# Reordering the branch-output transposes, gate sigmoids and readiness waits between the delta phase and the FFN down projection

A Trainium2 kernel in raw Bass, reviewed for correctness before it was run.

## The reference

~~~python
import math
import jax, jax.numpy as jnp
from jax import lax
import numpy as np
D_MODEL = 1024
BATCH = 1
SEQ = 2048
DEPTH = 1
DEC_BATCH = 8
DEC_SEQ = 4
PAST_LEN = 8192
PAGE_SIZE = 128
N_META = 16
EPS = 1e-6
HEAD_DIM = 64
N_HEADS_A = D_MODEL // 2 // HEAD_DIM
N_KV_HEADS = N_HEADS_A // 4
GROUP = N_HEADS_A // N_KV_HEADS
WINDOW = 128
BLOCK = 128
ROPE_THETA = 10000.0
SWA_CACHE = min(WINDOW, PAST_LEN)
DK = 128
DV = 128
N_HEADS_B = D_MODEL // 2 // DV
CONV_W = 4
CHUNK = 64
D_FF = -(-8 * D_MODEL // (3 * 256)) * 256
Q_A = N_HEADS_A * HEAD_DIM
KV_A = N_KV_HEADS * HEAD_DIM
QK_B = N_HEADS_B * DK
V_B = N_HEADS_B * DV
CONV_DIM = 2 * QK_B + V_B
IN_SIZES = (Q_A, KV_A, KV_A, CONV_DIM, V_B, N_HEADS_B, N_HEADS_B, 2 * D_MODEL)
IN_DIM = sum(IN_SIZES)
kernel_name = 'hybrid_swa_sink_gated_deltanet_step'
def _rms_norm(x, w):
    xf = x.astype(jnp.float32)
    y = xf * lax.rsqrt(jnp.mean(xf * xf, axis=-1, keepdims=True) + EPS)
    return (y * w.astype(jnp.float32)).astype(x.dtype)
def _gated_rms_norm(o, z, w):
    of = o.astype(jnp.float32)
    y = of * lax.rsqrt(jnp.mean(of * of, axis=-1, keepdims=True) + EPS) * w.astype(jnp.float32)
    return (y * jax.nn.silu(z.astype(jnp.float32))).astype(z.dtype)
def _l2norm(x):
    return x * lax.rsqrt(jnp.sum(x * x, axis=-1, keepdims=True) + EPS)
def _rope(x, pos):
    half = HEAD_DIM // 2
    inv = ROPE_THETA ** (-jnp.arange(half, dtype=jnp.float32) / half)
    ang = pos.astype(jnp.float32)[:, None] * inv[None, :]
    cos = jnp.cos(ang)[None, :, None, :]
    sin = jnp.sin(ang)[None, :, None, :]
    xf = x.astype(jnp.float32)
    x1, x2 = xf[..., :half], xf[..., half:]
    return jnp.concatenate([x1 * cos - x2 * sin, x2 * cos + x1 * sin], axis=-1).astype(x.dtype)
def _sink_softmax(s, sinks, mask):
    sk = sinks.astype(jnp.float32).reshape(N_KV_HEADS, GROUP, 1, 1)
    s = jnp.where(mask, s, -jnp.inf)
    m = jnp.maximum(jnp.max(s, axis=-1, keepdims=True), sk)
    p = jnp.exp(s - m)
    return p / (jnp.sum(p, axis=-1, keepdims=True) + jnp.exp(sk - m))
def _swa_prompt(q, k, v, sinks):
    B, T = q.shape[:2]
    nb = -(-T // BLOCK)
    pad = ((0, 0), (0, nb * BLOCK - T), (0, 0), (0, 0))
    qb = jnp.pad(q, pad).reshape(B, nb, BLOCK, N_KV_HEADS, GROUP, HEAD_DIM)
    kb = jnp.pad(k, pad).reshape(B, nb, BLOCK, N_KV_HEADS, HEAD_DIM)
    vb = jnp.pad(v, pad).reshape(B, nb, BLOCK, N_KV_HEADS, HEAD_DIM)
    def band(x):
        prev = jnp.concatenate([jnp.zeros_like(x[:, :1]), x[:, :-1]], axis=1)
        return jnp.concatenate([prev, x], axis=2)
    kband, vband = band(kb), band(vb)
    qi = jnp.arange(BLOCK)[:, None]
    kj = jnp.arange(2 * BLOCK)[None, :]
    rel = qi + BLOCK - kj
    in_win = (rel >= 0) & (rel <= WINDOW)
    first = jnp.arange(nb)[:, None, None] == 0
    mask = in_win[None] & ~(first & (kj < BLOCK)[None])
    s = jnp.einsum('bnqkgd,bnskd->bnkgqs', qb, kband, preferred_element_type=jnp.float32) * (HEAD_DIM ** -0.5)
    p = _sink_softmax(s, sinks, mask[None, :, None, None])
    o = jnp.einsum('bnkgqs,bnskd->bnqkgd', p.astype(v.dtype), vband)
    return o.reshape(B, nb * BLOCK, Q_A)[:, :T]
def _swa_sample(q, k, v, k_past, v_past, sinks):
    B, L = q.shape[:2]
    kc = jnp.concatenate([k_past.astype(k.dtype), k], axis=1)
    vc = jnp.concatenate([v_past.astype(v.dtype), v], axis=1)
    qg = q.reshape(B, L, N_KV_HEADS, GROUP, HEAD_DIM)
    qi = jnp.arange(L)[:, None]
    kj = jnp.arange(SWA_CACHE + L)[None, :]
    rel = qi + SWA_CACHE - kj
    mask = (rel >= 0) & (rel <= WINDOW)
    s = jnp.einsum('bqkgd,bskd->bkgqs', qg, kc, preferred_element_type=jnp.float32) * (HEAD_DIM ** -0.5)
    p = _sink_softmax(s, sinks, mask)
    o = jnp.einsum('bkgqs,bskd->bqkgd', p.astype(v.dtype), vc).reshape(B, L, Q_A)
    return o, kc[:, -SWA_CACHE:], vc[:, -SWA_CACHE:]
def _short_conv(u, past, w):
    T = u.shape[1]
    up = jnp.concatenate([past.astype(u.dtype), u], axis=1)
    y = up[:, 0:T] * w[0]
    for i in range(1, CONV_W):
        y = y + up[:, i:i + T] * w[i]
    return jax.nn.silu(y), up[:, T:]
def _gated_delta_chunk(S, q, k, v, g, beta):
    L = q.shape[2]
    gc = jnp.cumsum(g, axis=-1)
    incl = jnp.tril(jnp.ones((L, L), dtype=bool))
    strict = jnp.tril(jnp.ones((L, L), dtype=bool), -1)
    diff = gc[..., :, None] - gc[..., None, :]
    decay = jnp.where(incl, jnp.exp(jnp.where(incl, diff, 0.0)), 0.0)
    kk = jnp.einsum('bhid,bhjd->bhij', k, k)
    a_mat = jnp.where(strict, beta[..., :, None] * decay * kk, 0.0) + jnp.eye(L, dtype=jnp.float32)
    eg = jnp.exp(gc)
    rhs = beta[..., None] * (v - eg[..., None] * jnp.einsum('bhid,bhde->bhie', k, S))
    u = lax.linalg.triangular_solve(a_mat, rhs, left_side=True, lower=True, unit_diagonal=True)
    qk = jnp.einsum('bhid,bhjd->bhij', q, k) * decay
    o = eg[..., None] * jnp.einsum('bhid,bhde->bhie', q, S) + jnp.einsum('bhij,bhje->bhie', qk, u)
    w_last = jnp.exp(gc[..., -1:] - gc)
    S_new = jnp.exp(gc[..., -1])[..., None, None] * S + jnp.einsum('bhjd,bhj,bhje->bhde', k, w_last, u)
    return S_new, o
def _delta_prompt(S0, q, k, v, g, beta):
    m = N_META
    S, o_meta = _gated_delta_chunk(S0, q[:, :, :m], k[:, :, :m], v[:, :, :m], g[:, :, :m], beta[:, :, :m])
    def to_chunks(x):
        x = x[:, :, m:]
        B, H, T = x.shape[:3]
        x = x.reshape((B, H, T // CHUNK, CHUNK) + x.shape[3:])
        return jnp.moveaxis(x, 2, 0)
    xs = (to_chunks(q), to_chunks(k), to_chunks(v), to_chunks(g), to_chunks(beta))
    S, o = lax.scan(lambda c, t: _gated_delta_chunk(c, *t), S, xs)
    o = jnp.moveaxis(o, 0, 2)
    o = o.reshape(o.shape[0], o.shape[1], -1, DV)
    return S, jnp.concatenate([o_meta, o], axis=2)
def _layer(h, pos, k_past, v_past, s0, conv_past, w, prompt):
    (norm_mix, w_in, conv_w, a_log, dt_bias, sinks, gdn_norm,
     w_oa, w_ob, w_out, norm_ffn, w_gate, w_up, w_down) = w
    B, T, _ = h.shape
    xn = _rms_norm(h, norm_mix)
    split_idx = np.cumsum(IN_SIZES)[:-1].tolist()
    qa, ka, va, qkv_b, z, a, b, gate_logits = jnp.split(xn @ w_in, split_idx, axis=-1)
    qa = _rope(qa.reshape(B, T, N_HEADS_A, HEAD_DIM), pos)
    ka = _rope(ka.reshape(B, T, N_KV_HEADS, HEAD_DIM), pos)
    va = va.reshape(B, T, N_KV_HEADS, HEAD_DIM)
    if prompt:
        oa = _swa_prompt(qa, ka, va, sinks)
        k_state, v_state = ka[:, -SWA_CACHE:], va[:, -SWA_CACHE:]
    else:
        oa, k_state, v_state = _swa_sample(qa, ka, va, k_past, v_past, sinks)
    cb, conv_state = _short_conv(qkv_b, conv_past, conv_w)
    qb, kb, vb = jnp.split(cb, [QK_B, 2 * QK_B], axis=-1)
    def heads(x, d):
        return jnp.swapaxes(x.reshape(B, T, N_HEADS_B, d), 1, 2).astype(jnp.float32)
    qb = _l2norm(heads(qb, DK)) * (DK ** -0.5)
    kb = _l2norm(heads(kb, DK))
    vb = heads(vb, DV)
    beta = jnp.swapaxes(jax.nn.sigmoid(b.astype(jnp.float32)), 1, 2)
    g = jnp.swapaxes(-jnp.exp(a_log.astype(jnp.float32))
                     * jax.nn.softplus(a.astype(jnp.float32) + dt_bias.astype(jnp.float32)), 1, 2)
    if prompt:
        s_new, ob = _delta_prompt(s0.astype(jnp.float32), qb, kb, vb, g, beta)
    else:
        s_new, ob = _gated_delta_chunk(s0.astype(jnp.float32), qb, kb, vb, g, beta)
    ob = jnp.swapaxes(ob, 1, 2).astype(h.dtype)
    ob = _gated_rms_norm(ob, z.reshape(B, T, N_HEADS_B, DV), gdn_norm).reshape(B, T, V_B)
    ga, gb = jnp.split(jax.nn.sigmoid(gate_logits), 2, axis=-1)
    h = h + (ga * (oa @ w_oa) + gb * (ob @ w_ob)) @ w_out
    hn = _rms_norm(h, norm_ffn)
    h = h + (jax.nn.silu(hn @ w_gate) * (hn @ w_up)) @ w_down
    return h, k_state, v_state, s_new.astype(h.dtype), conv_state
def setup_inputs(seed: int = 0) -> dict:
    key = jax.random.key(seed)
    ks = jax.random.split(key, 24)
    f32 = jnp.float32
    def nrm(k, shape, scale):
        return jax.random.normal(k, shape, f32) * scale
    dt = jnp.exp(jax.random.uniform(ks[11], (DEPTH, N_HEADS_B), f32, math.log(1e-3), math.log(1e-1)))
    return {
        'x_prompt': nrm(ks[0], (BATCH, SEQ, D_MODEL), 1.0),
        'x_sample': nrm(ks[1], (DEC_BATCH, DEC_SEQ, D_MODEL), 1.0),
        'cache_swa_k': nrm(ks[2], (DEPTH, DEC_BATCH, SWA_CACHE, N_KV_HEADS, HEAD_DIM), 1.0),
        'cache_swa_v': nrm(ks[3], (DEPTH, DEC_BATCH, SWA_CACHE, N_KV_HEADS, HEAD_DIM), 1.0),
        'state_delta': nrm(ks[4], (DEPTH, DEC_BATCH, N_HEADS_B, DK, DV), 0.1),
        'state_conv': nrm(ks[5], (DEPTH, DEC_BATCH, CONV_W - 1, CONV_DIM), 1.0),
        'meta_tokens': nrm(ks[6], (N_META, D_MODEL), 1.0),
        'norm_mix': 1.0 + nrm(ks[7], (DEPTH, D_MODEL), 0.02),
        'w_in': nrm(ks[8], (DEPTH, D_MODEL, IN_DIM), D_MODEL ** -0.5),
        'conv_w': nrm(ks[9], (DEPTH, CONV_W, CONV_DIM), CONV_W ** -0.5),
        'a_log': jnp.log(jax.random.uniform(ks[10], (DEPTH, N_HEADS_B), f32, 1.0, 16.0)),
        'dt_bias': dt + jnp.log(-jnp.expm1(-dt)),
        'sinks': nrm(ks[12], (DEPTH, N_HEADS_A), 0.5),
        'gdn_norm': 1.0 + nrm(ks[13], (DEPTH, DV), 0.02),
        'w_oa': nrm(ks[14], (DEPTH, Q_A, D_MODEL), Q_A ** -0.5),
        'w_ob': nrm(ks[15], (DEPTH, V_B, D_MODEL), V_B ** -0.5),
        'w_out': nrm(ks[16], (DEPTH, D_MODEL, D_MODEL), D_MODEL ** -0.5),
        'norm_ffn': 1.0 + nrm(ks[17], (DEPTH, D_MODEL), 0.02),
        'w_gate': nrm(ks[18], (DEPTH, D_MODEL, D_FF), D_MODEL ** -0.5),
        'w_up': nrm(ks[19], (DEPTH, D_MODEL, D_FF), D_MODEL ** -0.5),
        'w_down': nrm(ks[20], (DEPTH, D_FF, D_MODEL), D_FF ** -0.5),
        'norm_final': 1.0 + nrm(ks[21], (D_MODEL,), 0.02),
    }
def reference(x_prompt, x_sample, cache_swa_k, cache_swa_v, state_delta, state_conv,
              meta_tokens, norm_mix, w_in, conv_w, a_log, dt_bias, sinks, gdn_norm,
              w_oa, w_ob, w_out, norm_ffn, w_gate, w_up, w_down, norm_final):
    B = x_prompt.shape[0]
    meta = jnp.broadcast_to(meta_tokens.astype(x_prompt.dtype)[None], (B, N_META, D_MODEL))
    hp = jnp.concatenate([meta, x_prompt], axis=1)
    hs = x_sample
    pos_p = jnp.arange(hp.shape[1], dtype=jnp.int32)
    pos_s = PAST_LEN + jnp.arange(hs.shape[1], dtype=jnp.int32)
    kp_l, vp_l, sp_l, cp_l = [], [], [], []
    ks_l, vs_l, ss_l, cs_l = [], [], [], []
    for l in range(DEPTH):
        w = (norm_mix[l], w_in[l], conv_w[l], a_log[l], dt_bias[l], sinks[l], gdn_norm[l],
             w_oa[l], w_ob[l], w_out[l], norm_ffn[l], w_gate[l], w_up[l], w_down[l])
        s0_p = jnp.zeros((B, N_HEADS_B, DK, DV), jnp.float32)
        c0_p = jnp.zeros((B, CONV_W - 1, CONV_DIM), hp.dtype)
        hp, kp, vp, sp, cp = _layer(hp, pos_p, None, None, s0_p, c0_p, w, True)
        hs, kn, vn, sn, cn = _layer(hs, pos_s, cache_swa_k[l], cache_swa_v[l], state_delta[l], state_conv[l], w, False)
        kp_l.append(kp); vp_l.append(vp); sp_l.append(sp); cp_l.append(cp)
        ks_l.append(kn); vs_l.append(vn); ss_l.append(sn); cs_l.append(cn)
    y_prompt = _rms_norm(hp, norm_final)[:, N_META:]
    y_sample = _rms_norm(hs, norm_final)
    return (y_prompt, y_sample,
            jnp.stack(kp_l), jnp.stack(vp_l), jnp.stack(sp_l), jnp.stack(cp_l),
            jnp.stack(ks_l), jnp.stack(vs_l), jnp.stack(ss_l), jnp.stack(cs_l))
_drawn_inputs = setup_inputs
def setup_inputs(seed=0):
    import zlib
    import numpy as np
    out = dict(_drawn_inputs(seed))
    spreads = {}
    factors = {'sinks': 167.185, 'gdn_norm': 8.0, 'norm_ffn': 4.048, 'norm_final': 20.779}
    for name, (base, spread) in spreads.items():
        noise = np.random.default_rng([zlib.crc32(name.encode()), seed]).standard_normal(out[name].shape)
        drawn = base * np.exp(spread * noise) if base else spread * noise
        out[name] = __import__('jax').numpy.asarray(drawn.astype(out[name].dtype))
    for name, factor in factors.items():
        out[name] = (out[name] * factor).astype(out[name].dtype)
    return out
~~~

## The kernel before

This version passed the check below.

Parts that the change does not touch are left out, as marked.

~~~python
import numpy as np
import concourse.bass as bass
from concourse import mybir
F32, F32R = mybir.dt.float32, mybir.dt.float32r
ALU, ACT = mybir.AluOpType, mybir.ActivationFunctionType
AX = mybir.AxisListType
P = 128
DM, SEQ, DFF = 1024, 2048, 2816
NMETA, NB, NL = 16, 8, 4
NS = NMETA + NB * NL
NG, NT = 4, 4
GROWS = NT * P
W = NS + GROWS
KD = DM // P
HD, NHA, NKV, GQ = 64, 8, 2, 4
WIN = 128
NH = 4
CH = 64
KVAB = 2 * NKV * HD + 2 * NH
NCONV = 12
CW = 4
PAST = 8192
EPS = 1e-6
SCALE = HD ** -0.5
BIG = 1e30
FFC, FFK = 2, DFF // P // 2
LEVELS = (1, 2, 4, 8, 16, 32)
SLEVELS = (1, 2, 4, 8)
QUARTERS = (1, 2, 2, 0, 0, 1, 1, 1, 1, 1, 1, 0, 1, 1, 1, 1, 0, 1)
assert sum(QUARTERS) * NT == 64
IN_DELTA = dict(inputs=2, scores=(3, 8), exp=(5, 10), transposes=(6, 11), values=(7, 13))
IN_DELTA_S = dict(inputs=1, scores=(2, 6), exp=(3, 7), transposes=(4, 8), values=(5, 13))
IN_CONV = dict(inputs=4, scores=(5, 7), exp=(5, 7), transposes=(6, 8), values=(7, 9))
C_Q, C_CONV, C_Z, C_A, C_GATE = 0, 768, 2304, 2816, 2824
UNITS = ([("a1", i) for i in range(4)] + [("a2", i) for i in range(3)] + [("conv", j) for j in range(NCONV)]
# ... lines 36 to 41 left out
UNIT_AT = {u: n for n, u in enumerate(UNITS)}
NU = len(UNITS)
RAW, HL, AHEAD = 2, 3, 2
PRE = 2
assert PRE == RAW == HL - 1 and NU % HL == 0 and NU % RAW == 1
CONST = {}
# ... lines 48 to 82 left out
def rope_tables():
# ... lines 84 to 88 left out
    small = np.concatenate([rows(np.arange(NMETA)), rows(PAST + np.tile(np.arange(NL), NB))])
    main = rows(NMETA + np.arange(SEQ)).reshape(NG, NT, P, HD).transpose(0, 2, 1, 3)
    return np.ascontiguousarray(small), np.ascontiguousarray(main.reshape(NG, P, NT * HD))
PCOL = {}
# ... lines 93 to 95 left out
NPCOL = sum(w for _, w in PCOL.values())
def program(nc, d):
# ... lines 98 to 114 left out
    S = place("S", [P, NH, P])
# ... lines 116 to 197 left out
    X, Y, PT = (place(n, [P, NH, P], F32, r_c + i * NH * P * 4) for i, n in enumerate(("X", "Y", "PT")))
# ... lines 199 to 205 left out
    bank = [nc.alloc_psum_tensor(f"bank{b}", [P, 512], F32) for b in range(8)]
    sems = {}
    def sem(name):
        if name not in sems:
            sems[name] = nc.alloc_semaphore(name)
# ... lines 211 to 249 left out
    NORM_A, NORM_B = (1, 3, 4), (5, 6, 7)
# ... lines 251 to 400 left out
    def group(g, first):
        tiles = (["S"] if first else []) + list(range(NT))
        ix = {t: i for i, t in enumerate(tiles)}
        F = int(first)
        MAIN = slice(NS, W)
        SM = slice(0, NS)
        WA = W // 2 if first else GROWS
        CA = slice(W - WA, W)
        CB = slice(0, W - WA)
# ... lines 410 to 412 left out
        LV = {t: (SLEVELS if t == "S" else LEVELS)[1:] for t in tiles}
# ... lines 414 to 418 left out
        with nc.Block() as block:
# ... lines 420 to 489 left out
            def _(pe):
# ... lines 491 to 530 left out
                for u in range(3):
                    w_h, w_l, mm = unit("a2", u)
                    for q, t in enumerate(tl):
# ... lines 534 to 539 left out
                        if u == 2:
                            last.then_inc(sem("a_ps"), 1)
                def feature_block(name, j, b, b2, ps, rd, rdn):
                    w_h, w_l, mm = unit(name, j)
                    kh = lambda k: w_h[:, P * k:P * (k + 1)]
# ... lines 545 to 547 left out
                    if first:
                        last.then_inc(sem(ps), 1)
                        claim(b2, rd, rdn)
                        last = t_out(mm, bank[b2][:, 0:WA], kh, kl, xnT[0], xnT[1], CB, list(range(KD)))
                    last.then_inc(sem(ps), 1)
                quarters = [0]
                gate_w = [None]
                def gate_quarter():
# ... lines 556 to 567 left out
                    if first and q == 3:
                        claim(4, "gate_eS", j + 1)
                        t_out(mm, bank[4][:, B4S:B4S + NS], kh, kl, xnT[0], xnT[1], SM, list(range(KD))).then_inc(sem("gate_ps"), 1)
                def attention_inputs(t):
                    i, n, s = ix[t], n_of(t), slot(t)
# ... lines 573 to 576 left out
                    claim(4, "att_in", 2 * i + 2)
                    nc.tensor.transpose(bank[4][:, B4K:B4K + n], qkv[0:n, s, 512:640], c("ident")[0:n, 0:n]).then_inc(sem("attT_ps"), 1)
                def attention_small():
                    attention_inputs("S")
                    pe.wait_ge(sem("att_in"), 2)
                    pe.wait_ge(sem("s_cache_in"), 32)
                    for hh in range(NHA):
# ... lines 584 to 590 left out
                        claim(4, "sc_done", hh + 1)
                        nc.tensor.matmul(bank[4][0:NS, 0:NS], q, kTS[ps, :], start=True, stop=True).then_inc(sem("sc_ps"), 1)
                        pe.wait_ge(sem("pexp_done"), hh + 1)
                        claim(7, "pT_rd1", hh + 1)
                        for b in range(NB):
                            nc.tensor.transpose(bank[7][:, NS * b:NS * (b + 1)], sc_s[:, WIN * b:WIN * (b + 1)], c("ident")[0:NS, 0:NS])
                        claim(3, "pT_rd1", hh + 1)
                        nc.tensor.transpose(bank[3][0:NS, 0:NS], sc_s[:, NB * WIN:], c("ident")[0:NS, 0:NS]).then_inc(sem("pT_ps"), 1)
                        pe.wait_ge(sem("pT_rd1"), hh + 1)
                        claim(4, "oa_done", hh + 1)
# ... lines 601 to 690 left out
                def delta(t):
# ... lines 692 to 721 left out
                    for q, l in enumerate(LV[t]):
# ... lines 723 to 727 left out
                        M = q4[f"m{q % 2}"]
# ... lines 729 to 800 left out
                            for x in range(NH):
                                last = nc.tensor.matmul(bank[3][:, P * x:P * (x + 1)], kw[rs, x, :], u[rs, x, :], start=True, stop=True)
                            last.then_inc(sem("dS_ps"), 1)
                            for x in range(NH):
                                nc.tensor.matmul(bank[5][rs, P * x:P * (x + 1)], qeT[:, x, rs], S[:, x, :], start=True, stop=False)
                                last = nc.tensor.matmul(bank[5][rs, P * x:P * (x + 1)], QK[rs, x, rs], u[rs, x, :],
                                                        start=False, stop=True)
                            last.then_inc(sem("o_ps"), 1)
                            beside(t, 15 + 2 * k)
                if first:
                    attention_small()
                pe.wait_ge(sem("conv_post"), NCONV * (1 + F))
                delta_rows(tiles[0])
                for t in tiles:
                    delta(t)
                assert quarters[0] == 64
                for j in range(NH):
                    feature_block("z", j, (1, 0)[j % 2], 2, "z_ps", "z_silu", j + 1)
                    if j == 0:
                        pe.wait_ge(sem("ob_done"), len(tiles))
                    claim(3 + j % 2, "prod_done", j + 1)
                    for t in range(NT):
                        last = nc.tensor.transpose(bank[3 + j % 2][:, P * t:P * (t + 1)], post[:, j, NS + P * t:NS + P * (t + 1)], c("ident"))
                    last.then_inc(sem("obT_ps"), 1)
                    claim(5, "prod_done", j + 1)
                    if first:
                        nc.tensor.transpose(bank[5][:, 0:NS], obS[:, j, :], c("ident")[0:NS, 0:NS]).then_inc(sem("obT_ps"), 1)
                for j in range(NH):
                    b = (6, 7)[j % 2]
                    claim(b, "oT_lo", (j + 1) * (1 + F))
                    for t in range(NT):
                        last = nc.tensor.transpose(bank[b][:, P * t:P * (t + 1)], qkv[:, t + 1, P * j:P * (j + 1)], c("ident"))
                    last.then_inc(sem("oaT_ps"), 1)
                    if first:
                        claim(5, "oT_lo", (j + 1) * (1 + F))
                        nc.tensor.transpose(bank[5][:, 0:NS], qkv[0:NS, 0, P * j:P * (j + 1)], c("ident")[0:NS, 0:NS]).then_inc(sem("oaT_ps"), 1)
                pe.wait_ge(sem("oT_hi"), NH * (1 + F))
                pe.wait_ge(sem("oT_lo"), NH * (1 + F))
                pe.wait_ge(sem("ob_lo"), NH)
                for i in range(4):
                    for br, name in enumerate(("oa", "ob")):
                        w_h, w_l, mm = unit(name, i)
                        for x in range(2):
                            kh = lambda k: w_h[:, 256 * (k % 4) + P * x:256 * (k % 4) + P * (x + 1)]
                            kl = lambda k: w_l[:, 256 * (k % 4) + P * x:256 * (k % 4) + P * (x + 1)]
                            ks = list(range(4 * br, 4 * br + 4))
                            b = ((0, 3), (1, 4))[br][x]
                            claim(b, "mix_rd", 2 * (2 * i + x + 1))
                            last = t_out(mm, bank[b][:, 0:WA], kh, kl, oT[0], oT[1], CA, ks)
                            last.then_inc(sem("mix_ps"), 1)
                            if first:
                                b = ((2, 5), (6, 7))[br][x]
                                claim(b, "mix_rd", 2 * (2 * i + x + 1))
                                last = t_out(mm, bank[b][:, 0:WA], kh, kl, oT[0], oT[1], CB, ks)
                                last.then_inc(sem("mixS_ps"), 1)
                pe.wait_ge(sem("mix_hi"), 8)
                pe.wait_ge(sem("mix_lo"), 8)
                def rows_block(name, u0, us, kt, x_h, x_l, ps, rd, rd0, between=lambda c2, u: None):
                    for c2 in range(2):
                        banks = [0, 1, 3, 4] if c2 == 0 else [5, 6, 7, 0]
                        for u in range(us):
                            w_h, w_l, mm = unit(name, u0 + us * c2 + u)
                            ks = [k for k in (2 * u, 2 * u + 1) if k < kt]
                            for q, t in enumerate(tl):
                                b = 2 if t == "S" else banks[t]
                                if u == 0:
                                    claim(b, rd, rd0 + len(tl) * c2 + q + 1)
                                last = n_out(mm, bank[b][:], x_h, x_l, rows_of(t), ks,
                                             lambda q: w_h[:, 512 * q:512 * (q + 1)], lambda q: w_l[:, 512 * q:512 * (q + 1)],
                                             u == 0, u == us - 1)
                                if u == us - 1:
                                    last.then_inc(sem(ps), 1)
                            between(c2, u)
                rows_block("out", 0, 4, 8, mixT[0], mixT[1], "out_ps", "h_done", 0)
                for q, t in enumerate(tl):
                    norm_transposes(pe, claim, t, q, q, hs[q % 2], NORM_A)
                pe.wait_ge(sem("xh_done"), 8 * len(tl))
                pe.wait_ge(sem("xl_done"), 8 * len(tl))
                def next_rows(c2, u):
                    t = u - 2
                    if c2 == 0 and t >= 0:
                        norm_transposes(pe, claim, t, len(tl) + t, t, xt[t], NORM_B)
                for cc in range(FFC):
                    for jj in range(FFK):
                        j = cc * FFK + jj
                        for br, name in enumerate(("wg", "wu")):
                            w_h, w_l, mm = unit(name, j)
                            kh = lambda k: w_h[:, P * k:P * (k + 1)]
                            kl = lambda k: w_l[:, P * k:P * (k + 1)]
                            b = ((0, 3), (1, 4))[br][j % 2]
                            s_ = ("sg_done", "hf_done")[br]
                            claim(b, s_, j + 1)
                            last = t_out(mm, bank[b][:, 0:WA], kh, kl, hnT[0], hnT[1], CA, list(range(KD)))
                            if first:
                                last.then_inc(sem(("ff_ps_g", "ff_ps_u")[br]), 1)
                                bs = ((2, 5), (6, 7))[br][j % 2]
                                claim(bs, s_, j + 1)
                                last = t_out(mm, bank[bs][:, 0:WA], kh, kl, hnT[0], hnT[1], CB, list(range(KD)))
                            last.then_inc(sem(("ff_ps_g", "ff_ps_u")[br]), 1)
                    pe.wait_ge(sem("hid_hi"), FFK * (cc + 1))
                    pe.wait_ge(sem("hid_lo"), FFK * (cc + 1))
                    if cc == 0:
                        rows_block("down", 0, 6, FFK, hid[0], hid[1], "down_ps", "h2_done", 0)
                    else:
                        rows_block("down", 12, 6, FFK, hid[0], hid[1], "down_ps", "h2_done", 2 * len(tl), next_rows)
            @block.scalar
            def _(act):
                chain = [0]
                def link(ins):
                    chain[0] += 1
                    ins.then_inc(sem("act_step"), 1)
                    act.wait_ge(sem("act_step"), chain[0])
                split = [PRE]
                def hi_until(name, i):
                    while split[0] <= min(UNIT_AT[(name, i)] + AHEAD, NU - 1):
                        n = split[0]
                        act.wait_ge(sem(f"raw_in{n % RAW}"), 16 * (n // RAW))
                        if n >= HL:
                            act.wait_ge(sem("unit_started"), n - HL + 2)
                        act.copy(wh[n % HL][:], raw[:, n % RAW, :]).then_inc(sem("hi_done"), 1)
                        split[0] += 1
                hi_until("a1", 0)
                if not first:
# ... lines 924 to 926 left out
                for q, t in enumerate(tl):
                    b = nbs[t] if t != "S" else 2
                    act.wait_ge(sem("a_ps"), q + 1)
                    act.copy(qkv[0:n_of(t), slot(t), 0:512], bank[b][0:n_of(t), :]).then_inc(sem("a_rd"), 1)
                for u in range(3):
                    hi_until("a2", u)
                for q, t in enumerate(tl):
                    b = [5, 6, 7, 0][t] if t != "S" else 2
                    act.wait_ge(sem("a_ps"), len(tl) + q + 1)
                    act.copy(qkv[0:n_of(t), slot(t), 512:768], bank[b][0:n_of(t), 0:256]).then_inc(sem("a_rd"), 1)
                    act.copy(ab[:, slot(t), :], bank[b][:, 256:264]).then_inc(sem("ab_rd"), 1)
                sl = slice(0 if first else 1, NT + 1)
                act.wait_ge(sem("dve_g"), 1)
# ... lines 940 to 944 left out
                def gate_logits():
# ... lines 946 to 953 left out
                    if first:
                        act.copy(gate[:, j, SM], bank[4][:, B4S:B4S + NS]).then_inc(sem("gate_eS"), 1)
                    act.copy(gate[:, j, MAIN], bank[0][:]).then_inc(sem("gate_e"), 1)
                def attention_inputs(t):
                    i, n, s = ix[t], n_of(t), slot(t)
                    act.wait_ge(sem("attT_ps"), i + 1)
                    if t == "S":
                        act.copy(qTs[:], bank[1][:, 0:GQ * NS].rearrange("p (a n) -> p a n", a=GQ))
                        act.copy(kTS[:], bank[4][:, B4K:B4K + NS]).then_inc(sem("att_in"), 1)
                        act.copy(kT[:, 1, P - NMETA:P], bank[4][:, B4K:B4K + NMETA]).then_inc(sem("att_in"), 1)
                    else:
                        act.copy(vn[:, t % 2, :], qkv[:, s, 640:768])
                        act.copy(qTt[:], bank[1][:].rearrange("p (a n) -> p a n", a=GQ)).then_inc(sem("att_in"), 1)
                        act.copy(kT[:, t % 2, :], bank[4][:, B4K:B4K + P]).then_inc(sem("att_in"), 1)
                def softmax_exp(t, r, x, buf, nx):
                    act.wait_ge(sem("att_m"), r + 1)
# ... lines 970 to 979 left out
                def attention_step(t, where, k):
                    if k == where["inputs"]:
                        attention_inputs(t)
                    for gk in range(NKV):
# ... lines 984 to 986 left out
                        if k == where["transposes"][gk]:
                            act.wait_ge(sem("pT_ps"), r + 1)
                            act.wait_ge(sem("rope_done"), len(tiles))
                            act.copy(pTm[:, 0:4, :], bank[1][:].rearrange("p (a n) -> p a n", a=4)).then_inc(sem("pT_rd0"), 1)
                for j in range(NCONV):
                    hi_until("conv", j)
# ... lines 993 to 996 left out
                    if first:
                        b2 = (1, 2)[j % 2]
                        act.copy(preM[j % 2][:, CW - 1:], bank[b2][:, 0:NMETA]).then_inc(sem("act_pre"), 1)
                        act.copy(preS[j % 2][:, :, CW - 1:], bank[b2][:, NMETA:NS].rearrange("p (b l) -> p b l", b=NB)).then_inc(sem("act_pre"), 1)
                        act.copy(pre[j % 2][:, CW - 1:CW - 1 + WA - NS], bank[b2][:, NS:WA])
                    act.copy(pre[j % 2][:, CW - 1 + GROWS - WA:],
                             bank[b][:, 0:WA]).then_inc(sem("conv_rd"), 1)
                    if j >= 1:
                        act.wait_ge(sem("conv_y"), j)
                        act.activation(post[:, j - 1, MAIN], cy[(j - 1) % 2][:, MAIN], ACT.Silu).then_inc(sem("conv_post"), 1)
                        if first:
                            act.activation(post[:, j - 1, SM], cy[(j - 1) % 2][:, SM], ACT.Silu).then_inc(sem("conv_post"), 1)
                        if j - 1 < 2 * NH:
                            if j >= 2:
                                act.wait_ge(sem("sum_ps"), j - 1)
                            act.wait_ge(sem("conv_post"), j * (1 + F))
                            act.activation(sqc[:, live], post[:, j - 1, live], ACT.Square).then_inc(sem("sqc_done"), 1)
                    if j == 3:
                        act.wait_ge(sem("gc_in"), 2 * len(spans))
# ... lines 1016 to 1020 left out
                act.wait_ge(sem("conv_y"), NCONV)
                act.activation(post[:, NCONV - 1, MAIN], cy[(NCONV - 1) % 2][:, MAIN], ACT.Silu).then_inc(sem("conv_post"), 1)
                if first:
                    act.activation(post[:, NCONV - 1, SM], cy[(NCONV - 1) % 2][:, SM], ACT.Silu).then_inc(sem("conv_post"), 1)
                act.wait_ge(sem("conv_post"), NCONV * (1 + F))
                hi_until("conv", NCONV - 1)
# ... lines 1027 to 1034 left out
                def delta(t):
                    i, n, s = ix[t], n_of(t), slot(t)
                    def bt(q, b, dst):
                        act.wait_ge(sem("bt_ps"), 3 * i + q + 1)
                        act.copy(q4[dst][:, :, 0:n], bank[b][:, 0:NH * n].rearrange("p (h n) -> p h n", h=NH)).then_inc(sem("bt_rd"), 1)
                    bt(0, 1, "kTd")
                    bt(1, 3, "qT")
# ... lines 1042 to 1053 left out
                    act.wait_ge(sem("Y_ps"), i + 1)
                    act.copy(Y[0:n, :, 0:n], bank[3][0:n, 0:NH * n].rearrange("p (h n) -> p h n", h=NH)).then_inc(sem("Y_done"), 1)
                    beside(t, 2)
                    lb = levels_before(t)
                    for q, l in enumerate(LV[t]):
                        act.wait_ge(sem("PT_ps"), lb + q + 1)
                        act.copy(PT[0:n, :, 0:n], bank[5][0:n, 0:NH * n].rearrange("p (h n) -> p h n", h=NH)).then_inc(sem("PT_done"), 1)
                        beside(t, 3 + 2 * q)
                        beside(t, 4 + 2 * q)
                    act.wait_ge(sem("WU_ps"), 2 * i + 1)
                    act.copy(q4["WT"][:, :, 0:n], bank[5][:, 0:NH * n].rearrange("p (h n) -> p h n", h=NH)).then_inc(sem("WT_rd"), 1)
                    act.wait_ge(sem("WU_ps"), 2 * i + 2)
                    act.copy(q4["U0"][0:n, :, :], bank[6][0:n, :].rearrange("p (h n) -> p h n", h=NH)).then_inc(sem("U_rd"), 1)
                    for k in range(13, 17):
                        beside(t, k)
                    act.wait_ge(sem("o_ps"), 1 if t == "S" else F + 2 * t + 2)
                    for x in range(NH):
                        link(act.activation(junk[0:n, :], bank[5][0:n, P * x:P * (x + 1)], ACT.Square, accum_out=ss[0:n, 8 + x:9 + x]))
                    act.copy(junk[0:n, 0:1], ss[0:n, 8:9]).then_inc(sem("osq_done"), 1)
                    beside(t, 17)
                if first:
                    attention_small()
                for t in tiles:
                    delta(t)
                for j in range(NH):
                    hi_until("z", j)
                    act.wait_ge(sem("z_ps"), (1 + F) * (j + 1))
                    if j >= 1:
                        act.wait_ge(sem("prod_done"), j)
                    if first:
                        act.activation(sz[:, CB], bank[2][:, 0:WA], ACT.Silu)
                    act.activation(sz[:, CA], bank[(1, 0)[j % 2]][:, 0:WA], ACT.Silu).then_inc(sem("z_silu"), 1)
                    if j == 0:
                        act.wait_ge(sem("gate_e"), 16)
                        if first:
                            act.wait_ge(sem("gate_eS"), 16)
                    act.wait_ge(sem("prod_done"), j + 1)
                    act.copy(oT[0][:, NH + j, live], prod[:, live]).then_inc(sem("ob_hi"), 1)
                for j in range(NH):
                    if first:
                        act.wait_ge(sem("oaT_ps"), 2 * j + 1)
                    else:
                        act.wait_ge(sem("oaT_ps"), j + 1)
                    act.copy(oT[0][:, j, MAIN], bank[(6, 7)[j % 2]][:]).then_inc(sem("oT_hi"), 1)
                    if first:
                        act.wait_ge(sem("oaT_ps"), 2 * j + 2)
                        act.copy(oT[0][:, j, SM], bank[5][:, 0:NS]).then_inc(sem("oT_hi"), 1)
                for j in (0, 8, 1, 9, 2, 10, 3, 11, 4, 12, 5, 13, 6, 14, 7, 15):
                    act.activation(gate[:, j, live], gate[:, j, live], ACT.Sigmoid).then_inc(sem("gate_done"), 1)
                for i in range(4):
                    hi_until("oa", i)
                    hi_until("ob", i)
                    for x in range(2):
                        j = 2 * i + x
                        act.wait_ge(sem("mix_f"), j + 1)
                        act.copy(mixT[0][:, j, live], mixt[2][:, live]).then_inc(sem("mix_hi"), 1)
                for u in range(8):
                    hi_until("out", u)
                for q, t in enumerate(tl):
                    act.wait_ge(sem("h_done"), len(tl) + q + 1)
                    if q >= 1:
                        act.wait_ge(sem("sq_done"), q)
                    norm_square(act, t, q, h[0:n_of(t), slot(t), :], sqj2)
                    if q >= 1:
                        norm_hi(act, tl[q - 1], q - 1, q - 1, hnT, "nffn", NORM_A)
                norm_hi(act, tl[-1], len(tl) - 1, len(tl) - 1, hnT, "nffn", NORM_A)
                act.wait_ge(sem("kv_out"), 16 * (2 + (2 * NB + 3 if first else 0)))
                for cc in range(FFC):
                    for jj in range(FFK):
                        j = cc * FFK + jj
                        hi_until("wg", j)
                        act.wait_ge(sem("ff_ps_g"), (1 + F) * (j + 1))
                        if j >= 2:
# ... lines 1127 to 1131 left out
                        act.wait_ge(sem("hf_done"), j + 1)
                        act.copy(hid[0][:, jj, live], hf[j % 2][:, live]).then_inc(sem("hid_hi"), 1)
                    for u in range(12):
                        hi_until("down", 12 * cc + u)
# ... lines 1136 to 1148 left out
                if first:
                    act.wait_ge(sem("h2_done"), 4 * len(tl))
                    last_square(act, ["S"])
            @block.gpsimd
# ... lines 1153 to 1210 left out
            def _(dve):
# ... lines 1212 to 1222 left out
                def lo_until(name, i):
                    while split[0] <= min(UNIT_AT[(name, i)] + AHEAD, NU - 1):
                        n = split[0]
                        dve.wait_ge(sem("hi_done"), n - PRE + 1)
                        v_.tensor_tensor(wl[n % HL][:], raw[:, n % RAW, :], wh[n % HL][:].bitcast(F32), ALU.subtract).then_inc(sem("lo_done"), 1)
                        split[0] += 1
                lo_until("a1", 0)
# ... lines 1230 to 1303 left out
                for j in range(NCONV):
# ... lines 1305 to 1318 left out
                    v_.tensor_copy(tail[:, j, :], pre[s][:, GROWS:]).then_inc(sem("tail_done"), 1)
                    taps(cy[s][:, MAIN], lambda i: pre[s][:, i:i + GROWS], j, GROWS).then_inc(sem("conv_y"), 1)
                    if j == 2:
                        dve.wait_ge(sem("gc_ps"), 1)
                        for n, sl, _ in spans:
# ... lines 1324 to 1327 left out
                            step(v_.tensor_scalar(tg1[0:n, sl, :], tg2[0:n, sl, :], -1.0, None, ALU.mult))
                            v_.tensor_tensor(eg[0:n, sl, NH:], rng(96), tg2[0:n, sl, :], ALU.subtract).then_inc(sem("gc_in"), 1)
                    if j == 10:
                        dve.wait_ge(sem("sum_ps"), 2 * NH)
# ... lines 1332 to 1394 left out
                def delta_out(t):
                    i, n = ix[t], n_of(t)
                    dve.wait_ge(sem("orr_done"), i + 1)
                    dst = obS[:] if t == "S" else post[:, 0:NH, col(t):col(t) + P]
                    v_.tensor_tensor(dst, bank[5][0:n, :].rearrange("p (h e) -> p h e", h=NH), bc(rr[0:n, 8:12], [n, NH, P]), ALU.mult).then_inc(sem("ob_done"), 1)
                def delta(t):
                    i, n, s = ix[t], n_of(t), slot(t)
# ... lines 1402 to 1412 left out
                    v_.tensor_tensor(q4["dA"][0:n, :, 0:n], row[0:n], bh(c("negA" + tag)[0:n, 0:n], [n, NH, n]), ALU.add).then_inc(sem("arg_done"), 1)
                    v_.tensor_tensor(q4["dT"][0:n, :, 0:n], row[0:n], bh(c("negT" + tag)[0:n, 0:n], [n, NH, n]), ALU.subtract).then_inc(sem("arg_done"), 1)
                    settle()
                    if i:
# ... lines 1417 to 1429 left out
                    link(v_.tensor_tensor(X[0:n, :, 0:n], q4["dA"][0:n, :, 0:n], bh(c("lm1")[0:n, 0:n], [n, NH, n]), ALU.mult))
                    v_.tensor_tensor(X[0:n, :, 0:n], bh(c("ident")[0:n, 0:n], [n, NH, n]), X[0:n, :, 0:n], ALU.subtract).then_inc(sem("X_done"), 1)
                    dve.wait_ge(sem("kk_ps"), 2 * i + 2)
                    dve.wait_ge(sem("dec_done"), 9 * i + 9)
# ... lines 1434 to 1441 left out
                    for q, l in enumerate(LV[t]):
# ... lines 1443 to 1447 left out
                        dve.wait_ge(sem("Y_done"), i + 1)
                        v_.tensor_tensor(Y[0:n, :, 0:n], Y[0:n, :, 0:n], bank[3][0:n, 0:NH * n].rearrange("p (h n) -> p h n", h=NH), ALU.subtract).then_inc(sem("XY_done"), 1)
                        dve.wait_ge(sem("XY_done"), lb + q + 1)
                        settle()
# ... lines 1452 to 1454 left out
                    if t == "S":
# ... lines 1456 to 1469 left out
                        dve.wait_ge(sem("WS_ps"), 1)
                        v_.tensor_tensor(u[0:NS], U0[0:NS], bank[1][0:NS, :].rearrange("p (h e) -> p h e", h=NH), ALU.subtract).then_inc(sem("u_done"), 1)
                        delta_rows(0)
                        dve.wait_ge(sem("dec_done"), 1)
# ... lines 1474 to 1487 left out
                    else:
# ... lines 1489 to 1491 left out
                        for k in range(P // CH):
                            e = 2 * t + k
                            rs = slice(CH * k, CH * (k + 1))
                            dve.wait_ge(sem("WS_ps"), F + e + 1)
                            v_.tensor_tensor(u[rs], U0[rs], bank[1][rs, :].rearrange("p (h e) -> p h e", h=NH), ALU.subtract).then_inc(sem("u_done"), 1)
                            if k == 1 and t + 1 < NT:
                                delta_rows(t + 1)
                            beside(t, 14 + 2 * k)
                            dve.wait_ge(sem("dS_ps"), (NB + 1) * F + e + 1)
                            dve.wait_ge(sem("o_ps"), F + e + 1)
                            for x in range(NH):
                                ins = v_.scalar_tensor_tensor(S[:, x, :], S[:, x, :], egl[:, x, k:k + 1], bank[3][:, P * x:P * (x + 1)], ALU.mult, ALU.add)
                                if x < NH - 1:
                                    step(ins)
                            ins.then_inc(sem("S_done"), 1)
                            settle()
                            dve.wait_ge(sem("S_done"), F + e + 1)
                            beside(t, 15 + 2 * k)
                if first:
                    attention_small()
                delta_rows(tiles[0])
                for t in tiles:
                    delta(t)
                delta_out(NT - 1)
                settle()
                for j in range(NH):
                    lo_until("z", j)
                    dve.wait_ge(sem("z_silu"), j + 1)
                    dve.wait_ge(sem("obT_ps"), (1 + F) * (j + 1))
                    if j >= 1:
                        dve.wait_ge(sem("ob_hi"), j)
                        dve.wait_ge(sem("ob_lo"), j)
                    if first:
                        step(v_.scalar_tensor_tensor(prod[:, SM], bank[5][:, 0:NS], p("gdn"), sz[:, SM], ALU.mult, ALU.mult))
                    v_.scalar_tensor_tensor(prod[:, MAIN], bank[3 + j % 2][:], p("gdn"), sz[:, MAIN], ALU.mult, ALU.mult).then_inc(sem("prod_done"), 1)
                    dve.wait_ge(sem("ob_hi"), j + 1)
                    settle()
                    v_.tensor_tensor(oT[1][:, NH + j, live], prod[:, live], oT[0][:, NH + j, live].bitcast(F32), ALU.subtract).then_inc(sem("ob_lo"), 1)
                for j in range(NH):
                    dve.wait_ge(sem("oT_hi"), (1 + F) * (j + 1))
                    if first:
                        v_.tensor_tensor(oT[1][:, j, SM], bank[5][:, 0:NS], oT[0][:, j, SM].bitcast(F32), ALU.subtract).then_inc(sem("oT_lo"), 1)
                    v_.tensor_tensor(oT[1][:, j, MAIN], bank[(6, 7)[j % 2]][:], oT[0][:, j, MAIN].bitcast(F32), ALU.subtract).then_inc(sem("oT_lo"), 1)
                for i in range(4):
                    lo_until("oa", i)
                    lo_until("ob", i)
                    for x in range(2):
                        j = 2 * i + x
                        dve.wait_ge(sem("mix_ps"), 4 * i + 3 + x)
                        dve.wait_ge(sem("gate_done"), 2 * j + 2)
                        if first:
                            dve.wait_ge(sem("mixS_ps"), 4 * i + 3 + x)
                            step(v_.tensor_tensor(mixt[0][:, CB], bank[(2, 5)[x]][:, 0:WA], gate[:, j, CB], ALU.mult))
                            step(v_.tensor_tensor(mixt[1][:, CB], bank[(6, 7)[x]][:, 0:WA], gate[:, 8 + j, CB], ALU.mult))
                        v_.tensor_tensor(mixt[0][:, CA], bank[(0, 3)[x]][:, 0:WA], gate[:, j, CA], ALU.mult).then_inc(sem("mix_rd"), 1)
                        v_.tensor_tensor(mixt[1][:, CA], bank[(1, 4)[x]][:, 0:WA], gate[:, 8 + j, CA], ALU.mult).then_inc(sem("mix_rd"), 1)
                        dve.wait_ge(sem("mix_rd"), 2 * j + 2)
                        settle()
                        v_.tensor_tensor(mixt[2][:, live], mixt[0][:, live], mixt[1][:, live], ALU.add).then_inc(sem("mix_f"), 1)
                        dve.wait_ge(sem("mix_hi"), j + 1)
                        v_.tensor_tensor(mixT[1][:, j, live], mixt[2][:, live], mixT[0][:, j, live].bitcast(F32), ALU.subtract).then_inc(sem("mix_lo"), 1)
                def add_rows(ps, done, base_n, banks, c2):
                    for q, t in enumerate(tl):
                        n = n_of(t)
                        b = 2 if t == "S" else banks[t]
                        dve.wait_ge(sem(ps), base_n + q + 1)
                        hh = h[0:n, slot(t), 512 * c2:512 * (c2 + 1)]
                        v_.tensor_tensor(hh, hh, bank[b][0:n, :], ALU.add).then_inc(sem(done), 1)
# ... lines 1560 to 1576 left out
                for cc in range(FFC):
                    for jj in range(FFK):
# ... lines 1579 to 1583 left out
                        if j >= 2:
                            dve.wait_ge(sem("hid_hi"), j - 1)
                        if first:
                            step(v_.tensor_tensor(hf[j % 2][:, CB], bank[(6, 7)[j % 2]][:, 0:WA], sg[j % 2][:, CB], ALU.mult))
                        v_.tensor_tensor(hf[j % 2][:, CA], bank[(1, 4)[j % 2]][:, 0:WA], sg[j % 2][:, CA], ALU.mult).then_inc(sem("hf_done"), 1)
                        dve.wait_ge(sem("hid_hi"), j + 1)
                        settle()
                        v_.tensor_tensor(hid[1][:, jj, live], hf[j % 2][:, live], hid[0][:, jj, live].bitcast(F32), ALU.subtract).then_inc(sem("hid_lo"), 1)
                    for c2 in range(2):
                        for u in range(6):
# ... lines 1594 to 1600 left out
                        if cc:
                            dve.wait_ge(sem("h2_done"), 2 * len(tl))
                        if cc == 1 and c2 == 0:
                            norm_lo(dve, NT - 1, len(tl) + NT - 1, NT - 1, xnT, "nmix", NORM_B)
# ... lines 1605 to 1620 left out
def kernel(**inputs):
# ... lines 1622 to 1626 left out
    def load(name, x):
        x = np.ascontiguousarray(x)
        arrays["in_" + name] = x
        d[name] = nc.dram_tensor("in_" + name, x.shape, mybir.dt.from_np(x.dtype), kind="ExternalInput").ap()
    def store(name, shape):
        d[name] = nc.dram_tensor("out_" + name, shape, F32, kind="ExternalOutput").ap()
# ... lines 1633 to 1702 left out
~~~

## The change

The change keeps the tensor engine busier around the mixing stage. The transposes of the attention output move into the z loop ahead of the delta-output transposes, so they no longer queue behind the whole z loop, and the first `oa` product starts before the delta half of `oT` is ready. The gate sigmoids are spread over the mixing loop, one pair ahead of use. `rows_block` takes per-chunk readiness semaphores, so the out and down projections no longer wait for every K chunk of `mixT` or `hid` before they begin.

~~~diff
--- before.py
+++ after.py
@@ -815,32 +815,33 @@
                     delta(t)
                 assert quarters[0] == 64
                 for j in range(NH):
                     feature_block("z", j, (1, 0)[j % 2], 2, "z_ps", "z_silu", j + 1)
-                    if j == 0:
-                        pe.wait_ge(sem("ob_done"), len(tiles))
-                    claim(3 + j % 2, "prod_done", j + 1)
-                    for t in range(NT):
-                        last = nc.tensor.transpose(bank[3 + j % 2][:, P * t:P * (t + 1)], post[:, j, NS + P * t:NS + P * (t + 1)], c("ident"))
-                    last.then_inc(sem("obT_ps"), 1)
-                    claim(5, "prod_done", j + 1)
-                    if first:
-                        nc.tensor.transpose(bank[5][:, 0:NS], obS[:, j, :], c("ident")[0:NS, 0:NS]).then_inc(sem("obT_ps"), 1)
-                for j in range(NH):
                     b = (6, 7)[j % 2]
                     claim(b, "oT_lo", (j + 1) * (1 + F))
                     for t in range(NT):
                         last = nc.tensor.transpose(bank[b][:, P * t:P * (t + 1)], qkv[:, t + 1, P * j:P * (j + 1)], c("ident"))
                     last.then_inc(sem("oaT_ps"), 1)
                     if first:
                         claim(5, "oT_lo", (j + 1) * (1 + F))
                         nc.tensor.transpose(bank[5][:, 0:NS], qkv[0:NS, 0, P * j:P * (j + 1)], c("ident")[0:NS, 0:NS]).then_inc(sem("oaT_ps"), 1)
+                    if j == 0:
+                        pe.wait_ge(sem("ob_done"), len(tiles))
+                    claim(3 + j % 2, "prod_done", j + 1)
+                    for t in range(NT):
+                        last = nc.tensor.transpose(bank[3 + j % 2][:, P * t:P * (t + 1)], post[:, j, NS + P * t:NS + P * (t + 1)], c("ident"))
+                    last.then_inc(sem("obT_ps"), 1)
+                    if first:
+                        claim(5, "prod_done", j + 1)
+                        nc.tensor.transpose(bank[5][:, 0:NS], obS[:, j, :], c("ident")[0:NS, 0:NS]).then_inc(sem("obT_ps"), 1)
                 pe.wait_ge(sem("oT_hi"), NH * (1 + F))
                 pe.wait_ge(sem("oT_lo"), NH * (1 + F))
-                pe.wait_ge(sem("ob_lo"), NH)
                 for i in range(4):
                     for br, name in enumerate(("oa", "ob")):
                         w_h, w_l, mm = unit(name, i)
+                        if i == 0 and br == 1:
+                            pe.wait_ge(sem("ob_hi"), NH)
+                            pe.wait_ge(sem("ob_lo"), NH)
                         for x in range(2):
                             kh = lambda k: w_h[:, 256 * (k % 4) + P * x:256 * (k % 4) + P * (x + 1)]
                             kl = lambda k: w_l[:, 256 * (k % 4) + P * x:256 * (k % 4) + P * (x + 1)]
                             ks = list(range(4 * br, 4 * br + 4))
@@ -852,16 +853,17 @@
                                 b = ((2, 5), (6, 7))[br][x]
                                 claim(b, "mix_rd", 2 * (2 * i + x + 1))
                                 last = t_out(mm, bank[b][:, 0:WA], kh, kl, oT[0], oT[1], CB, ks)
                                 last.then_inc(sem("mixS_ps"), 1)
-                pe.wait_ge(sem("mix_hi"), 8)
-                pe.wait_ge(sem("mix_lo"), 8)
-                def rows_block(name, u0, us, kt, x_h, x_l, ps, rd, rd0, between=lambda c2, u: None):
+                def rows_block(name, u0, us, kt, x_h, x_l, x_ready, ready0, ps, rd, rd0, between=lambda c2, u: None):
                     for c2 in range(2):
                         banks = [0, 1, 3, 4] if c2 == 0 else [5, 6, 7, 0]
                         for u in range(us):
                             w_h, w_l, mm = unit(name, u0 + us * c2 + u)
                             ks = [k for k in (2 * u, 2 * u + 1) if k < kt]
+                            if c2 == 0:
+                                for s_ in x_ready:
+                                    pe.wait_ge(sem(s_), ready0 + ks[-1] + 1)
                             for q, t in enumerate(tl):
                                 b = 2 if t == "S" else banks[t]
                                 if u == 0:
                                     claim(b, rd, rd0 + len(tl) * c2 + q + 1)
@@ -870,9 +872,9 @@
                                              u == 0, u == us - 1)
                                 if u == us - 1:
                                     last.then_inc(sem(ps), 1)
                             between(c2, u)
-                rows_block("out", 0, 4, 8, mixT[0], mixT[1], "out_ps", "h_done", 0)
+                rows_block("out", 0, 4, 8, mixT[0], mixT[1], ("mix_hi", "mix_lo"), 0, "out_ps", "h_done", 0)
                 for q, t in enumerate(tl):
                     norm_transposes(pe, claim, t, q, q, hs[q % 2], NORM_A)
                 pe.wait_ge(sem("xh_done"), 8 * len(tl))
                 pe.wait_ge(sem("xl_done"), 8 * len(tl))
@@ -896,14 +898,13 @@
                                 bs = ((2, 5), (6, 7))[br][j % 2]
                                 claim(bs, s_, j + 1)
                                 last = t_out(mm, bank[bs][:, 0:WA], kh, kl, hnT[0], hnT[1], CB, list(range(KD)))
                             last.then_inc(sem(("ff_ps_g", "ff_ps_u")[br]), 1)
-                    pe.wait_ge(sem("hid_hi"), FFK * (cc + 1))
-                    pe.wait_ge(sem("hid_lo"), FFK * (cc + 1))
+                    ready = ("hid_hi", "hid_lo")
                     if cc == 0:
-                        rows_block("down", 0, 6, FFK, hid[0], hid[1], "down_ps", "h2_done", 0)
+                        rows_block("down", 0, 6, FFK, hid[0], hid[1], ready, 0, "down_ps", "h2_done", 0)
                     else:
-                        rows_block("down", 12, 6, FFK, hid[0], hid[1], "down_ps", "h2_done", 2 * len(tl), next_rows)
+                        rows_block("down", 12, 6, FFK, hid[0], hid[1], ready, FFK, "down_ps", "h2_done", 2 * len(tl), next_rows)
             @block.scalar
             def _(act):
                 chain = [0]
                 def link(ins):
@@ -1082,30 +1083,32 @@
                         act.wait_ge(sem("prod_done"), j)
                     if first:
                         act.activation(sz[:, CB], bank[2][:, 0:WA], ACT.Silu)
                     act.activation(sz[:, CA], bank[(1, 0)[j % 2]][:, 0:WA], ACT.Silu).then_inc(sem("z_silu"), 1)
-                    if j == 0:
-                        act.wait_ge(sem("gate_e"), 16)
-                        if first:
-                            act.wait_ge(sem("gate_eS"), 16)
-                    act.wait_ge(sem("prod_done"), j + 1)
-                    act.copy(oT[0][:, NH + j, live], prod[:, live]).then_inc(sem("ob_hi"), 1)
-                for j in range(NH):
                     if first:
                         act.wait_ge(sem("oaT_ps"), 2 * j + 1)
                     else:
                         act.wait_ge(sem("oaT_ps"), j + 1)
                     act.copy(oT[0][:, j, MAIN], bank[(6, 7)[j % 2]][:]).then_inc(sem("oT_hi"), 1)
                     if first:
                         act.wait_ge(sem("oaT_ps"), 2 * j + 2)
                         act.copy(oT[0][:, j, SM], bank[5][:, 0:NS]).then_inc(sem("oT_hi"), 1)
-                for j in (0, 8, 1, 9, 2, 10, 3, 11, 4, 12, 5, 13, 6, 14, 7, 15):
-                    act.activation(gate[:, j, live], gate[:, j, live], ACT.Sigmoid).then_inc(sem("gate_done"), 1)
+                    act.wait_ge(sem("prod_done"), j + 1)
+                    act.copy(oT[0][:, NH + j, live], prod[:, live]).then_inc(sem("ob_hi"), 1)
+                def gate_sigmoids(j):
+                    for y in (j, KD + j):
+                        act.activation(gate[:, y, live], gate[:, y, live], ACT.Sigmoid).then_inc(sem("gate_done"), 1)
+                act.wait_ge(sem("gate_e"), 16)
+                if first:
+                    act.wait_ge(sem("gate_eS"), 16)
+                gate_sigmoids(0)
                 for i in range(4):
                     hi_until("oa", i)
                     hi_until("ob", i)
                     for x in range(2):
                         j = 2 * i + x
+                        if j + 1 < KD:
+                            gate_sigmoids(j + 1)
                         act.wait_ge(sem("mix_f"), j + 1)
                         act.copy(mixT[0][:, j, live], mixt[2][:, live]).then_inc(sem("mix_hi"), 1)
                 for u in range(8):
                     hi_until("out", u)
@@ -1515,8 +1518,12 @@
                 delta_out(NT - 1)
                 settle()
                 for j in range(NH):
                     lo_until("z", j)
+                    dve.wait_ge(sem("oT_hi"), (1 + F) * (j + 1))
+                    if first:
+                        v_.tensor_tensor(oT[1][:, j, SM], bank[5][:, 0:NS], oT[0][:, j, SM].bitcast(F32), ALU.subtract).then_inc(sem("oT_lo"), 1)
+                    v_.tensor_tensor(oT[1][:, j, MAIN], bank[(6, 7)[j % 2]][:], oT[0][:, j, MAIN].bitcast(F32), ALU.subtract).then_inc(sem("oT_lo"), 1)
                     dve.wait_ge(sem("z_silu"), j + 1)
                     dve.wait_ge(sem("obT_ps"), (1 + F) * (j + 1))
                     if j >= 1:
                         dve.wait_ge(sem("ob_hi"), j)
@@ -1526,13 +1533,8 @@
                     v_.scalar_tensor_tensor(prod[:, MAIN], bank[3 + j % 2][:], p("gdn"), sz[:, MAIN], ALU.mult, ALU.mult).then_inc(sem("prod_done"), 1)
                     dve.wait_ge(sem("ob_hi"), j + 1)
                     settle()
                     v_.tensor_tensor(oT[1][:, NH + j, live], prod[:, live], oT[0][:, NH + j, live].bitcast(F32), ALU.subtract).then_inc(sem("ob_lo"), 1)
-                for j in range(NH):
-                    dve.wait_ge(sem("oT_hi"), (1 + F) * (j + 1))
-                    if first:
-                        v_.tensor_tensor(oT[1][:, j, SM], bank[5][:, 0:NS], oT[0][:, j, SM].bitcast(F32), ALU.subtract).then_inc(sem("oT_lo"), 1)
-                    v_.tensor_tensor(oT[1][:, j, MAIN], bank[(6, 7)[j % 2]][:], oT[0][:, j, MAIN].bitcast(F32), ALU.subtract).then_inc(sem("oT_lo"), 1)
                 for i in range(4):
                     lo_until("oa", i)
                     lo_until("ob", i)
                     for x in range(2):
~~~

## The check

The check is the build for the chip, then a run in the instruction-level simulator with its race detector on. The run must end, and the outputs must be finite and agree with the reference within bounds. The ways it can end:

A. it passes
B. a data race: two accesses to the same memory (SBUF, PSUM or DRAM) that nothing orders, a PSUM bank conflict among them
C. a semaphore race: a wait that different increments can meet, or an increment or clear that is not ordered with a wait and can change what the wait sees
D. deadlock or hang: instructions wait on each other for ever, whether the build finds the cycle, the simulator stops, or the run times out
E. NaN or inf turns up in an output or on the way
F. wrong values: finite, but they differ from the reference by more than the check allows
G. a read of memory that was never written or still holds another tile's data, or an access out of bounds
H. the build refuses the kernel: no space, an operand or instruction that the hardware rules do not allow, or a check of the builder such as low-precision accumulation
I. the chip stops the program with an error

## The review, before the run

`claim(b, sem, n)` is not shown. Its uses read as: wait for the bank's previous release, then record the new one. The review assumes that.

**Bank 5, first group.** It now alternates within each j. The attention transpose takes it with `claim(5, "oT_lo", (j + 1) * (1 + F))`, then the delta transpose with `claim(5, "prod_done", j + 1)`.
- The second claim waits for `oT_lo` 2(j+1). DVE posts that after `oT_hi` 2(j+1), so both the ACT and DVE reads are over.
- The next trip waits for `prod_done` j+1, whose MAIN instruction follows a stepped SM read.
- At j = 0 the first claim comes before `pe.wait_ge(sem("ob_done"), len(tiles))`. It relies on the delta phase having released bank 5 with the semaphore of `delta_out`, the last reader. That claim is hidden.

**Banks 6/7, 3/4, 0/1, 2.** Trip j waits for the release of trip j-2 (bank 2: j-1). In `oa` 0, banks 0 and 2 wait for `z_silu` 4, bank 3 for `prod_done` 3 and bank 5 for `prod_done` 4. The Trainium skill's PSUM page makes engines sharing a bank and quadrant an error. Every handover here goes through a semaphore.

**Deadlock, trip j.**
- PE runs z, attention transposes, delta transposes.
- ACT runs silu, the `oT_hi` copy, then waits `prod_done` j+1.
- DVE runs `oT_lo`, then `z_silu` and `obT_ps`, then prod.
- PE's only wait on the same trip is the small delta transpose on `oT_lo`, which DVE now posts before it waits for `obT_ps`. No cycle.
- `hi_until("z", j)` splits unit z_j+2 and needs z_j started; that depends only on earlier trips.
- `hi_until("ob", 0)` needs ob0 started, which needs `ob_hi` and `ob_lo` 4. Both are finished in the z loop.

**Counts.** `oaT_ps` is j+1, or 2j+1 and 2j+2 when first; ACT waits exactly those. `oT_hi` and `oT_lo` end at 4 or 8. Each semaphore has one incrementing engine.

**Attention output in `qkv`.** The main transposes of j = 0 no longer follow the `ob_done` wait. DVE wrote these columns in attention steps beside the delta phase or before it. To finish delta(3), PE needs the last `u_done`, which comes after those writes with a `settle()` between. Ordered.

**Split oa/ob.** `oa` reads chunks 0–3 behind `oT_hi`/`oT_lo`. `ob` reads 4–7 behind the new waits at `if i == 0 and br == 1`. ACT and DVE may still write chunk 7 during `oa` 0; the bytes are disjoint.

**Gates.** The `gate_done` order is still 0, 8, 1, 9, and so on. `gate_sigmoids(0)` gives 2, and each j issues pair j+1 before waiting `mix_f`. DVE's 2j+2 is always reachable. The `gate_e`/`gate_eS` waits still precede the first sigmoid.

**`rows_block`.** For out, u waits 2, 4, 6, 8. For down, it waits 2, 4, 6, 8, 10, 11, plus 11 when cc = 1. `ks[-1]` exists at u = 5 (`[10]`). c2 = 1 needs no wait, since c2 = 0 reached the total. At c2 = 0 the out banks wait for `mix_rd` 14 or 16. On the second pass, down's bank 4 waits for `hf_done` 22. Argument positions match at all three calls. PE order still protects `hid` between the two cc passes.

**Numerics.** The same operations run on the same operands; only order changes. No shape or dtype changes.

**Least trusted: hidden overlays.** ACT now writes `oT[0][:, j, MAIN]` before the delta transposes have read `post[:, j]`, and at j = 0 in later groups possibly while `delta_out(NT - 1)` runs. If the first half of `oT` shared bytes with `post[:, 0:NH]` or `obS`, the old order was legal and this one races. A hidden DMA or Pool wait using final `oT_lo` as the end of the phase would break too. Memory is tight enough that `oT` must overlay something. Dead delta scratch or `post` slots 4–11 is the natural choice, because ob is an input of this stage. PE's in-order `oaT_ps` shows that the delta matmuls have finished with such scratch.

Chances: A 77%, B 11%, C 2%, D 4%, E 1%, F 3%, G 1%, H 1%, I 0%.

Forecast: A

## The result

The version passed the check.

## Which parts matter

Each of these was run through the same check:

- the change without its part at lines 819 to 839 (from `if j == 0:`) of the kernel before: deadlocked ("DeadlockException: Deadlock detected! / simulate(): machine quiescent with 24 timeline(s) still parked — deadlock: /   core 0 I-10801: parked on SemWait { wait: SyncWait { sync_type: semaphore, id: 203, ant_name: Some("oT_hi"), wait_mode: sem_ge_imm, wait_value: Some(2), wait_reg: None }, receive_overhead_ns: 7 }")
- the change without its part at lines 1101 to 1108 (from `for j in (0, 8, 1, 9, 2, 10, 3, 11, 4, 12, 5, 13, 6, 14, 7, 15):`) of the kernel before: deadlocked ("DeadlockException: Deadlock detected! / simulate(): machine quiescent with 20 timeline(s) still parked — deadlock: /   core 0 I-10797: parked on SemWait { wait: SyncWait { sync_type: semaphore, id: 218, ant_name: Some("ob_hi"), wait_mode: sem_ge_imm, wait_value: Some(1), wait_reg: None }, receive_overhead_ns: 11 }")

## Why

**The z loop, three engines at once.** The first run shows that PE's order must move with that of ACT and DVE. It takes lines 819 to 839 out of the change, so PE returns to its old order while ACT and DVE keep the new one.
- PE, code order: the whole z loop (z block, then delta transposes) comes first. Only after it come the attention transposes that increment `oaT_ps`.
- ACT, trip j: silu, `act.wait_ge(sem("oaT_ps"), 2 * j + 1)`, the copy that increments `oT_hi`, then the wait on `prod_done`.
- DVE, trip j: `dve.wait_ge(sem("oT_hi"), (1 + F) * (j + 1))` comes before the `prod` instruction that increments `prod_done`.

The tool names `oT_hi` with value 2, which is DVE's wait at j = 0 when F is 1. DVE waits for ACT's copies, and ACT waits for PE's attention transposes. PE cannot reach those without leaving the z loop. Reading `claim` as a wait on the bank's previous release, PE stops at j = 1 at the latest, at `claim(5, "prod_done", j + 1)`, which needs `prod_done` 1 from DVE. The tool text shows only one parked wait; the rest of the cycle is read from the code.

In the full version PE issues the attention transposes before the delta transposes of the same trip. ACT can therefore post `oT_hi`, and DVE posts `oT_lo` before it waits for `obT_ps`. PE's small delta transpose on bank 5 needs exactly that `oT_lo`. Had DVE's `oT_lo` block stayed in its own later loop, DVE would wait for `obT_ps` 2 while PE, ahead of the second increment, waited for `oT_lo` 2 (not run).

**The moved `ob_hi` copy.** The second run takes out lines 1101 to 1108. That part adds `act.copy(oT[0][:, NH + j, live], prod[:, live]).then_inc(sem("ob_hi"), 1)` at its new place, while the copy's old place is already gone. No increment of `ob_hi` remains. DVE posts `prod_done` 1, then reaches `dve.wait_ge(sem("ob_hi"), j + 1)` at j = 0. The tool shows a wait on `ob_hi` with value 1. This is a missing increment rather than a crossed order. The run says nothing by itself about the spread sigmoids in the same part.

**Gates.** `gate_sigmoids(0)` brings `gate_done` to 2, and each trip j below 7 issues pair j+1 before `act.wait_ge(sem("mix_f"), j + 1)`. DVE's `2 * j + 2` is always met. Issuing pair j after that wait would cross with DVE (not run).

**Split `oa`/`ob`.** `oa` reads chunks 0 to 3 behind `oT_hi` and `oT_lo`. The first `ob` product waits for `ob_hi` and `ob_lo` at NH before it reads chunks 4 to 7. Without those waits PE could read chunk 7 while it is still being written (not run).

**`rows_block`.** At c2 = 0 the wait is `ready0 + ks[-1] + 1`: 2, 4, 6, 8 for out, and 2 to 11 for down. On the second down pass `ready0` is `FFK`. With 0 there, the first pass's counts would already satisfy the waits (not run).

**Not settled.** The body of `claim`, the releases of bank 5 before the z loop and the byte overlays of `oT` are not printed. The passing run found no race there, but does not show which line orders them. No run removes the DVE move, the `ob` waits or the per-chunk waits. Whether the change is faster is not shown.

## On a chip

No chip run is shown. The Trainium skill's PSUM page says that two engines on one bank and quadrant at once raise a hardware error and can give wrong data, so the new alternation on bank 5 rests on its semaphores under real timing; by the printed code each handover of bank 5 back to PE after the first claim in the z loop goes through `oT_lo` or `prod_done`, and the handovers from PE to the readers go through `oaT_ps`, `oT_hi` and `obT_ps`, with the body of `claim` unseen.

## The review in hindsight

The forecast was right. The step that decided it was "PE's only wait on the same trip is the small delta transpose on `oT_lo`, which DVE now posts before it waits for `obT_ps`. No cycle." The first run with a part left out shows that the loop deadlocks when PE alone keeps the old order; it does not test the order of DVE's `oT_lo` post and `obT_ps` wait, which rests on reading the code. The trace listed each engine's sequence and then checked the crossing points, which is the right method.

One argument was thinner than it read. For `qkv` the review said that the last `u_done` comes after the attention writes. DVE's `delta` also runs `beside(t, 14 + 2 * k)` and `beside(t, 15 + 2 * k)` after the `u_done` of k = 1, so that sentence alone does not prove it. The printed `IN_DELTA` ends at `values=(7, 13)`, which puts the last attention step before them if `beside`'s number is that step. Citing it would have closed the point as far as the printed code allows.

The overlay concern was fairly placed at low weight. The pass does not bear it out, although the placement itself is not printed.

## What to carry to other kernels

When a loop that several engines walk in step is reordered, write out each engine's new order and check every wait against the increments ahead of it; one engine left in the old order deadlocked this kernel. When an instruction that carries an increment is moved, confirm that it still exists exactly once, because losing the copy that increments `ob_hi` parked the run on its first wait.
